# A change to a kernel

A Trainium2 kernel in raw Bass. Each change is traced through the code before it is run; then its result is given, and at the end why.

## The inputs

From the reference program:

~~~python
D_MODEL = 1024
BATCH = 1
SEQ = 1024
DEPTH = 2
DEC_BATCH = 8
DEC_SEQ = 4
PAST_LEN = 1024
PAGE_SIZE = 128
MIX_WIDTH = D_MODEL
HEAD_DIM = 64
RET_HEADS = 4
RET_V = MIX_WIDTH // 4 // RET_HEADS
RET_QK = RET_V // 2
RET_THETA = 10000.0
HG_HEADS = 4
HG_V = MIX_WIDTH // 4 // HG_HEADS
HG_K = HG_V
SWA_HD = HEAD_DIM
SWA_HEADS = (MIX_WIDTH // 2) // SWA_HD
SWA_KV = 2
SWA_GROUP = SWA_HEADS // SWA_KV
WINDOW = 128
SWA_BUF = WINDOW
ROT_DIM = SWA_HD // 4
ROPE_THETA = 500000.0
CHUNK = 128
D_FF = 4 * D_MODEL
ALPHA = (2.0 * DEPTH) ** 0.25
BETA = (8.0 * DEPTH) ** -0.25
LN_EPS = 1e-5
RMS_EPS = 1e-6
IN_SPLITS = (RET_HEADS * RET_QK, RET_HEADS * RET_QK, RET_HEADS * RET_V, RET_HEADS * RET_V,
             HG_HEADS * HG_K, HG_HEADS * HG_K, HG_HEADS * HG_V, HG_HEADS * HG_V,
             SWA_HEADS * SWA_HD, SWA_KV * SWA_HD, SWA_KV * SWA_HD)
V_PARTS = (2, 6, 10)
IN_COLS = sum(IN_SPLITS)
kernel_name = 'hymba_retention_hgrn2_swa_deepnorm_step'
def setup_inputs(seed: int = 0) -> dict:
    key = jax.random.key(seed)
    ks = jax.random.split(key, 20)
    nrm = jax.random.normal
    col_scale = jnp.concatenate([jnp.full((c,), BETA if i in V_PARTS else 1.0, jnp.float32)
                                 for i, c in enumerate(IN_SPLITS)])
    return {
        'x_prompt': nrm(ks[0], (BATCH, SEQ, D_MODEL), jnp.float32),
        'x_sample': nrm(ks[1], (DEC_BATCH, DEC_SEQ, D_MODEL), jnp.float32),
        'state_ret': 0.5 * nrm(ks[2], (DEPTH, DEC_BATCH, RET_HEADS, RET_QK, RET_V), jnp.float32),
        'state_hgrn': 0.5 * nrm(ks[3], (DEPTH, DEC_BATCH, HG_HEADS, HG_K, HG_V), jnp.float32),
        'cache_swa_k': nrm(ks[4], (DEPTH, DEC_BATCH, SWA_BUF, SWA_KV, SWA_HD), jnp.float32),
        'cache_swa_v': nrm(ks[5], (DEPTH, DEC_BATCH, SWA_BUF, SWA_KV, SWA_HD), jnp.float32),
        'w_in': nrm(ks[6], (DEPTH, D_MODEL, IN_COLS), jnp.float32) * (D_MODEL ** -0.5) * col_scale,
        'w_out': nrm(ks[7], (DEPTH, MIX_WIDTH, D_MODEL), jnp.float32) * (MIX_WIDTH ** -0.5) * BETA,
        'swa_sinks': 0.5 * nrm(ks[8], (DEPTH, SWA_HEADS), jnp.float32),
        'hg_lb_raw': 0.1 * nrm(ks[9], (DEPTH, HG_HEADS * HG_K), jnp.float32),
        'hg_norm_w': 1.0 + 0.1 * nrm(ks[10], (DEPTH, HG_V), jnp.float32),
        'ln_mix_g': 1.0 + 0.1 * nrm(ks[11], (DEPTH, D_MODEL), jnp.float32),
        'ln_mix_b': 0.1 * nrm(ks[12], (DEPTH, D_MODEL), jnp.float32),
        'w_up': nrm(ks[13], (DEPTH, D_MODEL, D_FF), jnp.float32) * (D_MODEL ** -0.5),
        'w_down': nrm(ks[14], (DEPTH, D_FF, D_MODEL), jnp.float32) * (D_FF ** -0.5) * BETA,
        'ln_ffn_g': 1.0 + 0.1 * nrm(ks[15], (DEPTH, D_MODEL), jnp.float32),
        'ln_ffn_b': 0.1 * nrm(ks[16], (DEPTH, D_MODEL), jnp.float32),
    }
def setup_inputs(seed=0):
    import zlib
    import numpy as np
    out = dict(_drawn_inputs(seed))
    spreads = {}
    factors = {'swa_sinks': 125.339, 'hg_norm_w': 3.218}
    for name, (base, spread) in spreads.items():
        noise = np.random.default_rng([zlib.crc32(name.encode()), seed]).standard_normal(out[name].shape)
        drawn = base * np.exp(spread * noise) if base else spread * noise
        out[name] = __import__('jax').numpy.asarray(drawn.astype(out[name].dtype))
    for name, factor in factors.items():
        out[name] = (out[name] * factor).astype(out[name].dtype)
    return out
~~~

## The kernel

This version passes the check below. Parts that the changes do not touch are left out, as marked.

~~~python
from contextlib import ExitStack
from typing import NamedTuple
import numpy as np
import concourse.bass as bass
from concourse import mybir
F32 = mybir.dt.float32
F32R = mybir.dt.float32r
I32 = mybir.dt.int32
F8 = mybir.dt.float8e4
ALU = mybir.AluOpType
ACT = mybir.ActivationFunctionType
AX = mybir.AxisListType.X
P = 128
DM = 1024
KT = DM // P
# ... lines 16 to 19 left out
TOK = SEQ + ROWS_S
CHUNKS = SEQ // P
TILES = CHUNKS + 1
# ... lines 23 to 36 left out
LATE_AT = EARLY * P
# ... lines 38 to 51 left out
HALVES = [64, 32, 16, 8, 4, 2, 1]
# ... lines 53 to 57 left out
LEVEL_AT = {4: (4, 0), 5: (4, 256), 6: (5, 0), 0: (5, 256), 1: (0, 0), 2: (0, 256), 3: (3, 256)}
# ... lines 59 to 67 left out
def shape_constants():
# ... lines 69 to 102 left out
    for i, half in enumerate(HALVES):
        blk, off = np.divmod(np.arange(64), half)
        lo = blk * 2 * half
        m = (p[:, None] >= lo[None]) & (p[:, None] < lo[None] + half)
        lev[:, 0, i] = m
        lev[:, 1, i] = m if half < NL else 0
# ... lines 109 to 120 left out
        self.sem, self.names, self.next = sem, names.split(), 0
# ... lines 122 to 125 left out
    def at(self, name, n):
        return n * len(self.names) + (self.names.index(name) + 2)
    def before(self, n):
        return n * len(self.names) + 1
class Chunk(NamedTuple):
    n: object
    w: object
    p: int
    t: object
# ... lines 135 to 140 stand in the diff
UNITS += [(2, f, c) for f in range(2) for c in range(TCH)]
UP_INDEX = {u: i for i, u in enumerate(UNITS)}
# ... lines 143 to 156 left out
    if (step, place) not in PLACES:
# ... lines 158 to 174 left out
DOWN_PRODUCTS = (Down((0, 0), None, (0, 0), None, 1), Down((1, 1), "S1", (0, 0), "T1", 1),
# ... lines 176 to 178 left out
DCH = 4
# ... lines 180 to 193 left out
def build(nc, A):
    ctx = ExitStack()
    with ctx:
        where = [16512]
        def place(name, shape, dt, at):
            n = 4
            for s in shape[1:]:
                n *= s
            assert at + n <= 229344, (name, at + n)
            return nc.alloc_sbuf_tensor_at(name, shape, dt, offset=at), at + n
# ... lines 204 to 236 left out
        X0 = sb.here[0]
# ... lines 238 to 250 left out
        D0 = X0 + 53376
# ... lines 252 to 276 left out
        s_keep, at = place("s_keep", [P, FBLOCKS, 512], F32, u0)
        t_keep, at = place("t_keep", [P, FBLOCKS, WIDTH], F32, at)
# ... lines 279 to 309 left out
        assert D0 == X0 + 53376 and X0 + 142592 <= XEND
        half_at = (69760, 78464)
        half_hi, half_lo, half_raw = ([[place(f"{name}{j}{s}", [P, DCH, w], dt, X0 + half_at[j] + 4 * DCH * w * part)[0]
                                        for s, (_, w) in enumerate(SIDES)] for j in range(2)]
                                      for name, dt, part in (("half_hi", F32R, 1), ("half_lo", F32R, 0), ("half_raw", F32, 0)))
        u_spare, _ = place("u_spare", [P, KT, TOK], F32, u0)
        def half(part, j, s):
            w = SIDES[s][1]
            if j < 2:
                return {"hi": half_hi, "lo": half_lo, "raw": half_raw}[part][j][s][:]
            return {"hi": u_lo, "lo": u_hi, "raw": u_spare}[part][:, :, 512:512 + w // 2]
        sb = region(X0 + 120960)
        xn0 = sb("xn0", [P, DM])
        sb = region(X0 + 125216)
        xin0 = sb("xin0", [P, DM])
        xn_mix = [xn0, sb("xn1", [P, DM])]
        ln_g = sb("ln_g", [P, DM])
        ln_b = sb("ln_b", [P, DM])
        assert sb.here[0] <= XEND
        sb = region(X0 + 104064)
        xn_ffn = [sb(f"xn_f{i}", [P, DM]) for i in range(2)]
        xn = [xn_mix, xn_ffn]
        lng = [ln_g, sb("ln_g_f", [P, DM])]
        lnb = [ln_b, sb("ln_b_f", [P, DM])]
        assert sb.here[0] <= X0 + 120960
        xin = [[xin0, place("xin1", [P, DM], F32, X0 + 98944)[0]],
               [place(f"xin{i}_f", [P, DM], F32, X0 + a)[0] for i, a in enumerate((49152, 138368))]]
        sb = region(D0)
# ... lines 338 to 345 left out
        wl_hi = [place(f"wl_hi{i}", [P, KT, GROUP_B], F32R, D0 + at)[0] for i, at in enumerate((0, 24576))]
        wl_lo = [place(f"wl_lo{i}", [P, KT, GROUP_B], F32R, D0 + at)[0] for i, at in enumerate((8192, 16384))]
        wl_raw = [place(f"wl_raw{i}", [P, KT, GROUP_B], F32, D0 + at)[0] for i, at in enumerate((8192, 16384))]
        l_flat = place("l_flat", [P, LATE_W], F32, D0 + 32768)[0]
        l_out = [place(f"l_out{i}", [P, 4 * P], F32, X0 + 127008 + 2048 * i)[0] for i in range(2)]
        at = D0 + 16384
        wo_hi = [place(f"wo_hi{i}", [P, KT, P], F32R, at + 8192 * i)[0] for i in range(2)]
# ... lines 353 to 360 stand in the diff
        hb1_at = sb.here[0]
        hb = [hb0, sb("hb1", [P, COLS - 512])]
        hv1_at = sb.here[0]
# ... lines 364 to 385 left out
        assert sb.here[0] <= D0
# ... lines 387 to 421 left out
        s0_r, at = place("s0_r", [P, NB, 64], F32, hb1_at)
        s0_h, at = place("s0_h", [P, 2, NB, 64], F32, at)
        spT, at = place("spT", [P, 2, P], F32, at)
        spN, at = place("spN", [P, 2, P], F32, at)
# ... lines 426 to 436 left out
        parts, _ = place("parts", [P, 512], F32, r_qx_at)
        assert p1 <= mc0 and sb.here[0] <= mc0, (p1, sb.here[0], mc0)
        ps = ctx.enter_context(nc.psum_tensor("ps", [P, 8, 512], F32))
# ... lines 440 to 446 left out
        x0_in = [sem(f"x0_in{t}") for t in range(TILES)]
# ... lines 448 to 457 left out
        sd = Steps(sem("split_dve"), "lo")
# ... lines 459 to 475 left out
        wo_in = [sem(f"wo_in{i}") for i in range(2)]
        wo_hi_done = sem("wo_hi_done")
        wo_lo_done = sem("wo_lo_done")
        out_ready = sem("out_ready")
        out_free = sem("out_free")
# ... lines 481 to 529 left out
        cd = Steps(sem("cat_dve"), "lo")
# ... lines 531 to 536 left out
        dpe = Steps(sem("decode_pe"), "ckT s T w o parts st_r")
        dd = Steps(sem("decode_dve"), "zx x0 x1 s mx m nm sk den rden p0 p1 T o0 o1 r hm h")
        da = Steps(sem("decode_act"), "ck e0 e1 sk T w o0 o1 parts")
# ... lines 540 to 556 left out
        def prompt_chunk(l, i, p):
            return Chunk(n=l * TILES + (i * 2 + p), w=l * CHUNKS + (i * 2 + p), p=p, t=i * 2 + p, rows=P,
                         loads=l * (5 - p) + (i + 1), prompt=True)
        def chunk_at(l, t):
            if not 0 <= t < TILES:
                return None
            return prompt_chunk(l, t // 2, t % 2) if t < CHUNKS else decode_chunk(l)
        def decode_chunk(l):
            return Chunk(n=l * TILES + CHUNKS, w=(l + 1) * CHUNKS, p=0, t=CHUNKS, rows=ROWS_S, loads=(l + 1) * 5,
# ... lines 566 to 570 left out
        def norm_no(l, which, t):
            return (2 * l + which) * TILES + pos(l, which, t)
# ... lines 573 to 577 left out
        def split_no(l, which, t):
            return TILES + norm_no(l, which, t)
# ... lines 580 to 582 left out
        def res_banks(l, which, t):
            if which:
                return 0 if l + 1 == DEPTH and pos(l, which, t) == TILES - 1 else 6
# ... lines 586 to 590 left out
        def stored(l, v):
            return 16 * (v // NHO + 1)
        def late_block(v):
# ... lines 594 to 599 stand in the diff
            return SEVENS * l + b - PLAIN
        def product_done(l, b, i, s):
            return UPS * l + len(UNITS) + 2 * NPROD * (b - PLAIN) + 2 * i + s + 1
# ... lines 603 to 654 left out
        def _(sp):
# ... lines 656 to 705 left out
            def load_x(l, which, t):
                n, p, rows = norm_no(l, which, t), pos(l, which, t) % 2, tile_rows(t)
                if pos(l, which, t) >= 2:
                    sp.wait_ge(nq.sem, nq.at("g", n - 2))
                    sp.wait_ge(na.sem, na.at("sq", n - 2))
                src = "x"
                if l or which:
                    src = "y"
                    before = (l, 0) if which else (l - 1, 1)
                    sp.wait_ge(y_out[pos(*before, t) % 2], y_stores(*before, t))
                sp.dma_start(xin[which][p][0:rows, :], A[src][t * P:t * P + rows, :]).then_inc(x_in[p], 16)
# ... lines 717 to 720 left out
            def load_ln(l, which):
                sp.dma_start(lng[which][:], A[("ln_mix_g", "ln_ffn_g")[which]][l:l + 1, :].broadcast_to([P, DM])).then_inc(ln_in, 16)
                sp.dma_start(lnb[which][:], A[("ln_mix_b", "ln_ffn_b")[which]][l:l + 1, :].broadcast_to([P, DM])).then_inc(ln_in, 16)
            def load_wo(l, s):
                n, j = 16 * l + s, s % KT
                cols = slice(j * P, (j + 1) * P)
                if s == 0:
                    sp.wait_ge(late_ready, UNITS_B * (l + 1))
# ... lines 729 to 740 stand in the diff
                if b == 2:
                    sp.wait_ge(wu_hi_done, 4 * l + 1)
# ... lines 743 to 775 left out
            def load_wd(l, n):
# ... lines 777 to 791 left out
                if j < 3:
                    sp.dma_start(wd_part("raw", j), src).then_inc(wd_in[j], 16)
# ... lines 794 to 879 left out
            def mix(l):
                first, n7 = l * TILES, l * TILES + CHUNKS - 1
                def next_h(t):
                    sp.wait_ge(rp.sem, rp.at("kc", first + t - 2))
                    sp.wait_ge(rv.sem, rv.at("v", first + t - 2))
                    sp.wait_ge(gg.sem, gg.at("s1", first + t - 2))
                    load_h(t, t % 2, tile_rows(t))
                def next_v(t):
                    sp.wait_ge(mpe.sem, mpe.at("st", first + t - 2))
# ... lines 889 to 948 left out
                load_x(l, 0, 0)
# ... lines 950 to 958 left out
                sp.wait_ge(rp.sem, rp.at("kc", l * TILES + CHUNKS))
                sp.wait_ge(rv.sem, rv.at("v", l * TILES + CHUNKS))
                for b in range(NB):
                    rows = slice(NL * b, NL * b + NL)
                    sp.dma_start(A["s_swa_k"][bass.ds(l, 1), b, WIN - NL:WIN, :], rot_k[rows, :, :])\
# ... lines 964 to 969 stand in the diff
                for pr in range(2):
                    sp.dma_start(A["s_state_hgrn"][bass.ds(l, 1), :, 2 * pr:2 * pr + 2, :, :]
                                 .rearrange("l b j k v -> (j k) (l b) v"), s0_h[:, pr, :, :]).then_inc(decode_out, 16)
            def attend_out(l):
                sp.wait_ge(phase_end, 4 * (2 * l + 2))
                sp.wait_ge(kv_out, (l + 1) * 32)
                sp.wait_ge(state_out, (l + 1) * 128)
# ... lines 977 to 985 stand in the diff
                load_wo(l, 13)
                load_x(l, 0, 3)
# ... lines 988 to 990 left out
                load_wo(l, 14)
                load_x(l, 0, 4)
                store_y(l, 0, 2)
                load_wo(l, 15)
                load_x(l, 0, 5)
# ... lines 996 to 998 left out
            def feed(l):
                load_x(l, 0, 6)
                load_x(l, 0, 7)
                store_y(l, 0, 4)
                store_y(l, 0, 5)
                load_x(l, 0, 8)
# ... lines 1005 to 1087 left out
            for t in range(4, TILES):
# ... lines 1089 to 1096 left out
        def _(pe):
# ... lines 1098 to 1108 left out
            def input_tile(t):
                pe.wait_ge(x0_in[t], 16)
                if t >= 2:
                    pe.wait_ge(sa.sem, sa.at("hi", t - 2))
                    pe.wait_ge(sd.sem, sd.at("lo", t - 2))
                split_tile(t, x0[t], tile_rows(t), 6 * (t % 2))
            def back(l, which, t):
                rows, banks = tile_rows(t), res_banks(l, which, t)
                n = norm_no(l, which, t)
                if which:
                    pe.wait_ge(down_free, piece_free(l, LAST - 1, 1 if t < 4 else 3))
                    if t in (0, 1):
                        pe.wait_ge(down_free, piece_free(l, LAST, 1))
# ... lines 1122 to 1128 stand in the diff
                    pe.wait_ge(sa.sem, sa.at("hi", split_no(l, which, 3)))
                    pe.wait_ge(sd.sem, sd.at("lo", split_no(l, which, 3)))
                elif banks and n:
                    pe.wait_ge(nd.sem, nd.at("res", n - (2 if t == 6 and not which else 1)))
                for k in range(KT):
                    last = transpose(ps[0:rows, banks + k // 4, (k % 4) * P:(k % 4 + 1) * P],
                                     acc(k, t * P, t * P + rows, which), P)
                last.then_inc(npe.step("T"), 1)
            def again(l, which, t):
                n, m, k = norm_no(l, which, t), split_no(l, which, t), pos(l, which, t)
                pe.wait_ge(nq.sem, nq.at("b", n))
                if k:
                    pe.wait_ge(sa.sem, sa.at("hi", m - 1))
                    pe.wait_ge(sd.sem, sd.at("lo", m - 1))
                elif which:
                    pe.wait_ge(down_free, piece_free(l, LAST - 1, 3))
                if which and k == len(SPLIT_AT):
                    pe.wait_ge(down_free, piece_free(l, LAST, 1))
                if t == 4 and not which:
                    pe.wait_ge(nd.sem, nd.at("res", n + 1))
                split_tile(m, xn[which][k % 2], tile_rows(t), split_banks(l, which, t))
            def proj_unit(l, G, j):
# ... lines 1151 to 1158 left out
                if G == 0:
                    m = split_no(l - 1, 1, t) if l else t
                    pe.wait_ge(sd.sem, sd.at("lo", m))
# ... lines 1162 to 1165 left out
                hi, lo = (wi_first_hi, wi_first_lo) if l and not G else (wi_hi[q], wi_lo[q])
# ... lines 1167 to 1173 left out
            def late_unit(l, v):
                (G, b), n = late_block(v), UNITS_B * l + v
                cols, tok = slice(b * P, b * P + P), slice(LATE_AT, TOK)
# ... lines 1177 to 1182 left out
                hi, lo = wl_hi[G % 2], wl_lo[G % 2]
# ... lines 1184 to 1218 left out
            def mix(l):
# ... lines 1220 to 1243 left out
                def heads_keys(c):
                    pe.wait_ge(gp.sem, gp.at("kst", c.n))
                    if not c.prompt:
                        pe.wait_ge(cd.sem, cd.before(c.n))
# ... lines 1248 to 1250 left out
                def heads_weights(c, f):
# ... lines 1252 to 1257 left out
                    for i in LEVEL_ORDER if c.prompt else (1, *DECODE_LEVELS):
                        bank, at = LEVEL_AT[i]
# ... lines 1260 to 1275 left out
                        if i == 3:
                            pe.wait_ge(cd.sem, cd.before(c.n))
# ... lines 1278 to 1363 left out
                def decode_heads_out(c):
# ... lines 1365 to 1377 left out
                    last.then_inc(dpe.step("parts"), 1)
# ... lines 1379 to 1385 left out
                    pe.wait_ge(da.sem, da.at("parts", l))
# ... lines 1387 to 1407 left out
                def window_weights(c, h, wave):
# ... lines 1409 to 1415 left out
                    for i, head in enumerate(WAVES[wave]):
                        for s in range(2):
                            e = 2 * i + s
                            bank = ((4, 5), (1, 3))["AB".index(wave)][e // 4]
# ... lines 1420 to 1465 left out
                def dense(step, place):
# ... lines 1467 to 1469 left out
                    for unit in out:
                        out_unit(l, unit, unit, slice(0, 512))
                def mix_step(step):
                    g, f, h = chunk_at(l, step + 1), chunk_at(l, step), chunk_at(l, step - 1)
                    if f:
                        front_transposes(f, chunk_at(l, step - 2))
# ... lines 1476 to 1481 stand in the diff
                        front_scores(f, h, "A")
                        front_ret(f, h)
# ... lines 1484 to 1503 left out
                    if step == 4:
                        late_turn(l, UNITS_B - 1)
# ... lines 1506 to 1511 stand in the diff
                dense(-1, "q")
                for step in range(TILES + 1):
# ... lines 1514 to 1530 stand in the diff
                last.then_inc(out_ready, 1)
            def attend_out(l):
# ... lines 1533 to 1547 stand in the diff
                if i in (0, 2, 12, 15):
                    pe.wait_ge(wu_hi_done, 4 * l + b + f + 1)
                    pe.wait_ge(wu_lo_done, 4 * l + b + f + 1)
                if b == 0 and f == 0:
                    pe.wait_ge(sd.sem, sd.at("lo", split_no(l, 0, (3, 5, 8)[c])))
                if i >= 3:
                    pe.wait_ge(up_free, len(UNITS) * l + i - 2)
                else:
                    pe.wait_ge(out_free, 24 * l + 22 + i)
                tok = slice(C0[c], C0[c] + CW[c])
                cols = slice(f * P, (f + 1) * P)
                hi, lo = (wu1_hi, wu1_lo) if b == 1 else (wu_hi, wu_lo)
                for k in range(KT):
                    last = three(ps[:, 3 + i % 3, 0:CW[c]], hi[:, k, cols], lo[:, k, cols],
# ... lines 1562 to 1569 left out
            def product(l, b, i, s):
# ... lines 1571 to 1578 left out
                if b == PLAIN and i < 4:
                    if i == 0:
                        pe.wait_ge(sa.sem, sa.at("hi", split_no(l, 0, 8)))
                        pe.wait_ge(sd.sem, sd.at("lo", split_no(l, 0, 8)))
# ... lines 1583 to 1593 left out
                for k in range(4):
                    hi, lo = token_part(tokens, k, s)
# ... lines 1596 to 1602 left out
            def down_group(l, g, e, weights, tokens, first, last):
# ... lines 1604 to 1606 left out
                for k in range(DCH):
                    hi, lo = tokens(k)
                    done = three(out, wd_tile("hi", weights, k, d), wd_tile("lo", weights, k, d), hi, lo,
# ... lines 1610 to 1633 left out
            def down_half(l, m, e):
# ... lines 1635 to 1642 left out
                if place == 0:
                    pe.wait_ge(down_free, piece_free(l, LAST - 1, g))
                    if l + 1 < DEPTH and s == 1:
                        pe.wait_ge(sa.sem, sa.at("hi", split_no(l, 1, LAST_ORDER[l][1 + e])))
                        pe.wait_ge(sd.sem, sd.at("lo", split_no(l, 1, LAST_ORDER[l][1 + e])))
                hi, lo = half("hi", m % 3, s), half("lo", m % 3, s)
# ... lines 1649 to 1725 left out
        def _(act):
# ... lines 1727 to 1729 left out
            copy = nc.scalar.copy
            def input_tile(t):
                rows, banks = tile_rows(t), 6 * (t % 2)
                act.wait_ge(spe.sem, spe.at("T", t))
                copy(u_hi[:, :, t * P:t * P + rows], both(ps[:, banks:banks + 2, :])[:, :, 0:rows]).then_inc(sa.step("hi"), 1)
# ... lines 1735 to 1752 left out
            def high(l, which, t):
                rows, banks = tile_rows(t), split_banks(l, which, t)
                act.wait_ge(spe.sem, spe.at("T", split_no(l, which, t)))
                copy(u_hi[:, :, t * P:t * P + rows], both(ps[:, banks:banks + 2, :])[:, :, 0:rows]).then_inc(sa.step("hi"), 1)
            def split_wi(l, G):
# ... lines 1758 to 1766 left out
                if l and not G:
                    copy(wi_first_hi[:], wi_first_raw[:]).then_inc(wi_hi_done, 1)
                elif n == 0:
                    copy(wi_hi[0][:, 0:4], wi_raw[:, 0:4]).then_inc(half_hi_done, 1)
                    copy(wi_hi[0][:, 4:8], wi_raw[:, 4:8]).then_inc(wi_hi_done, 1)
                else:
                    copy(wi_hi[q][:], wi_raw[:]).then_inc(wi_hi_done, 1)
            def store_unit(l, G, j):
# ... lines 1775 to 1778 left out
                copy(h_out[v % NHO][:], ps[:, 2 + v % 4, 0:GROUP]).then_inc(proj_free, 1)
            def split_late(l, G):
# ... lines 1781 to 1788 left out
                copy(wl_hi[G % 2][:], wl_raw[G % 2][:]).then_inc(wl_hi_done, 1)
            def flatten_late(l, v):
                n = UNITS_B * l + v
                act.wait_ge(late_ready, n + 1)
                copy(l_flat[:], ps[:, 6 + v % 2, 0:LATE_W]).then_inc(late_flat, 1)
            def rows_late(l, v):
# ... lines 1795 to 1799 left out
                copy(l_out[n % 2][0:ROWS_S, w:w + P], ps[0:ROWS_S, 6 + v % 2, w:w + P]).then_inc(late_free, 1)
# ... lines 1801 to 1836 left out
            def mix(l):
                def gates_sigmoid(c):
# ... lines 1839 to 1847 left out
                    copy(g_q[:], ps[:, 0, 256:512].rearrange("p (a b) -> p a b", a=2)).then_inc(gh.step("q"), 1)
# ... lines 1849 to 1858 left out
                def front_copies(c):
                    act.wait_ge(tpe.sem, tpe.at("r", c.n))
                    act.wait_ge(rd.sem, rd.at("qi", c.n))
                    copy(r_kT[:], ps[:, 1, P:2 * P]).then_inc(ga.step("kTr"), 1)
                    copy(s_kT[:, c.p, :], ps[:, 1, 2 * P:3 * P]).then_inc(ga.step("kTs"), 1)
                    act.wait_ge(tpe.sem, tpe.at("q", c.n))
                    copy(s_qT[:], ps[:, 2, :].rearrange("p (a b) -> p a b", a=4)).then_inc(ga.step("qT"), 1)
# ... lines 1866 to 1873 left out
                def heads_square(c):
                    rows = c.rows
                    if not c.prompt:
                        act.wait_ge(dpe.sem, dpe.at("parts", l))
                        copy(parts[:], ps[:, 1, :]).then_inc(da.step("parts"), 1)
# ... lines 1879 to 1898 left out
                def window_weights(c):
                    act.wait_ge(wpe.sem, wpe.at("TA", c.w))
                    copy(probT[:, 0].rearrange("p k g s c -> p k (g s c)"), ps[:, 4:6, :]).then_inc(wa.step("TA"), 1)
                    act.wait_ge(wpe.sem, wpe.at("TB", c.w))
                    for kv, name in enumerate(("TB0", "TB")):
                        copy(probT[:, 1, kv].rearrange("p g s c -> p (g s c)"), ps[:, 1 + 2 * kv, :]).then_inc(wa.step(name), 1)
# ... lines 1905 to 1908 left out
                def decode_keys(c):
                    act.wait_ge(dpe.sem, dpe.at("ckT", l))
                    copy(ckT[:], both(ps[:, 4:6, :])).then_inc(da.step("ck"), 1)
# ... lines 1912 to 1917 left out
                def decode_window(c):
# ... lines 1919 to 1924 left out
                    copy(s_prob[:, :, 0:P], ps[:, 5, 0:256].rearrange("p (a b) -> p a b", a=2)).then_inc(da.step("w"), 1)
                    act.wait_ge(dpe.sem, dpe.at("o", l))
                    for kv in range(2):
                        d = slice(64 * kv, 64 * kv + 64)
                        src = ps[d, 4, 0:256].rearrange("p (b kv g l) -> p kv g b l", b=NB, kv=2, g=4)[:, kv]
                        copy(u_hi[d, 4:8, SEQ:TOK].rearrange("p g (b l) -> p g b l", b=NB), src)\
                            .then_inc(da.step(f"o{kv}"), 1)
# ... lines 1932 to 1961 left out
                        window_exps(f, "A")
# ... lines 1963 to 2001 left out
                for step in range(TILES + 1):
                    mix_step(step)
            def split_wo(l, s):
                n, q = 16 * l + s, s % 2
                act.wait_ge(wo_in[q], 48 * (8 * l + s // 2 + 1))
# ... lines 2007 to 2017 stand in the diff
                if b == 2:
                    act.wait_ge(wu_in[0], 16 * (2 * l + 2))
                    act.wait_ge(up_ready, up_no(l, 0, 1, 2) + 1)
                    for f in range(2):
                        cols = slice(f * P, f * P + P)
                        copy(wu_hi[:, :, cols], wu_raw[:, :, cols]).then_inc(wu_hi_done, 1)
                    return
                hi, raw = ((wu_hi, wu_raw), (wu1_hi, wu1_raw))[b]
                act.wait_ge(wu_in[b], 16 * ((2 - b) * l + 1))
                copy(hi[:], raw[:]).then_inc(wu_hi_done, 1)
            def split_wd(l, n):
# ... lines 2029 to 2036 left out
                src = s_keep[:, DCH * c:DCH * c + DCH, :] if kind in ("S1", "S2") else wd_part("raw", j)
                copy(wd_part("hi", j), src).then_inc(wd_hi_done, 1)
            def hid_high(l, n):
# ... lines 2040 to 2048 left out
                copy(hid_hi[j][:], src).then_inc(hid_hi_done, 1)
            def half_high(l, m):
                s = LAST_SIDES[l][m // DCHUNKS]
                act.wait_ge(half_in[m % 3], half_landed(l, m))
                copy(half("hi", m % 3, s), half("raw", m % 3, s)).then_inc(hid_hi_done, 1)
            def first_down(l, g):
                act.wait_ge(down_ready, step_done(l, DCHUNKS - 1, g))
                copy(quarter_of(0, 0, g), piece_of(g)).then_inc(down_free, 1)
            def attend_out(l):
                act.wait_ge(state_out, (l + 1) * 128)
                act.wait_ge(kv_out, (l + 1) * 32)
                act.wait_ge(cache_out, (l + 1) * (16 * (2 + 2 * NB)))
# ... lines 2061 to 2070 stand in the diff
                        split_wu(l, j // 5)
            def rectify(l, b, f, c):
                n = up_no(l, b, f, c)
# ... lines 2074 to 2079 left out
            def side_high(l, s, m):
                act.wait_ge(tv[s].sem, tv[s].at(m.lower(), l))
                copy(t_hi[s][m][:], t_raw[s][m][:]).then_inc(ta[s].step(m), 1)
            def weight_high(l, b, i):
# ... lines 2084 to 2091 left out
                copy(wq_hi[m][:], w_quarter(m)).then_inc(wq_hi_done, 1)
            def first_product(l, b, s):
# ... lines 2094 to 2098 left out
                copy(v1[s][:], ps[:, bank_of(l, b, 0, s), 0:w]).then_inc(xa.step(f"v{s}"), 1)
# ... lines 2100 to 2200 left out
        def _(dve):
# ... lines 2202 to 2231 left out
            def input_tile(t):
# ... lines 2233 to 2235 left out
                v.tensor_tensor(u_lo[:, :, tok], both(ps[:, banks:banks + 2, :])[:, :, 0:rows], u_hi[:, :, tok],
                                ALU.subtract).then_inc(sd.step("lo"), 1)
# ... lines 2238 to 2246 left out
            def center(l, which, t):
# ... lines 2248 to 2251 left out
                if n >= 2:
                    before = y_stores(l, which, t) - 16
# ... lines 2254 to 2259 stand in the diff
            def norm(l, which, t):
                n, p, rs = norm_no(l, which, t), pos(l, which, t) % 2, slice(0, tile_rows(t))
                to = xn[which][p]
# ... lines 2263 to 2267 left out
            def low(l, which, t):
# ... lines 2269 to 2271 left out
                v.tensor_tensor(u_lo[:, :, tok], both(ps[:, banks:banks + 2, :])[:, :, 0:rows], u_hi[:, :, tok], ALU.subtract)\
                    .then_inc(sd.step("lo"), 1)
# ... lines 2274 to 2288 left out
            def project(l):
                if not l:
# ... lines 2291 to 2297 left out
                    for t in range(4, TILES):
# ... lines 2299 to 2319 left out
            def mix(l):
# ... lines 2321 to 2364 left out
                def heads_weights(c):
# ... lines 2366 to 2375 left out
                    for i in LEVEL_ORDER if c.prompt else DECODE_LEVELS:
                        half = HALVES[i]
# ... lines 2378 to 2380 left out
                        bank, at = LEVEL_AT[i]
# ... lines 2382 to 2390 left out
                def front_levels(c):
# ... lines 2392 to 2409 left out
                    for i in range(NLEV) if c.prompt else DECODE_LEVELS:
                        half = HALVES[i]
# ... lines 2412 to 2414 left out
                        v.tensor_tensor(to[:, :, half:], gb[:, :, half:], mid, ALU.subtract).then_inc(gd.step(f"ar{i}"), 1)
# ... lines 2416 to 2448 left out
                def decode_queries(c):
# ... lines 2450 to 2452 left out
                    for kv in range(2):
                        d = slice(64 * kv, 64 * kv + 64)
                        v.tensor_copy(qxs[d, :, kv, :, :],
                                      ps[d, 2, :].rearrange("p (g t) -> p g t", g=4)[:, :, 0:ROWS_S]
                                      .rearrange("p g (b l) -> p b g l", b=NB)).then_inc(dd.step(f"x{kv}"), 1)
# ... lines 2458 to 2534 left out
                def decode_window(c):
                    dve.wait_ge(dpe.sem, dpe.at("T", l))
                    v.tensor_copy(spT[:], ps[:, 4, 0:256].rearrange("p (a b) -> p a b", a=2)).then_inc(dd.step("T"), 1)
                    for kv in range(2):
                        d = slice(64 * kv, 64 * kv + 64)
                        dve.wait_ge(da.sem, da.at(f"o{kv}", l))
                        src = ps[d, 4, 0:256].rearrange("p (b kv g l) -> p kv g b l", b=NB, kv=2, g=4)[:, kv]
                        tok = (d, slice(4, 8), slice(SEQ, TOK))
                        v.tensor_tensor(u_lo[tok].rearrange("p g (b l) -> p g b l", b=NB), src,
                                        u_hi[tok].rearrange("p g (b l) -> p g b l", b=NB), ALU.subtract)\
                            .then_inc(dd.step(f"o{kv}"), 1)
# ... lines 2546 to 2550 left out
                def heads_low(c):
                    dve.wait_ge(ca.sem, ca.at("hi", c.n))
                    tok = slice(c.t * P, c.t * P + c.rows)
                    v.tensor_tensor(u_lo[:, 0:4, tok], ps[:, 3, :].rearrange("p (k c) -> p k c", c=P)[:, :, 0:c.rows],
                                    u_hi[:, 0:4, tok], ALU.subtract).then_inc(cd.step("lo"), 1)
# ... lines 2556 to 2636 left out
            def side_t1(l, s):
                S, raw, tmp = tv[s], t_raw[s]["T1"], t_tmp[s]["T1"]
                dve.wait_ge(sd.sem, sd.at("lo", split_no(l, 0, 8 if s else 3)))
# ... lines 2640 to 2643 left out
            def side_t2(l, s):
                S, raw = tv[s], t_raw[s]["T2"]
# ... lines 2646 to 2649 left out
            def side_t3(l, s):
                if s:
                    dve.wait_ge(y_out[0], y_stores(l, 0, 8))
                S, raw, tmp = tv[s], t_raw[s]["T3"], t_tmp[s]["T3"]
# ... lines 2654 to 2657 left out
            def side_t4(l, s):
                if s:
                    dve.wait_ge(y_out[1], y_stores(l, 0, 7))
                S, raw = tv[s], t_raw[s]["T4"]
# ... lines 2662 to 2716 left out
            def down_sums(l, n):
                (i, c), j = divmod(n, DCHUNKS), wd_buffer(n)
                ks = slice(DCH * c, DCH * c + DCH)
                kind, raw, keep = DOWN_PRODUCTS[i].w_sum, wd_raw[j][:], s_keep[:, ks, :]
# ... lines 2721 to 2734 left out
                kind, raw, keep = DOWN_PRODUCTS[i].h_sum, hid_raw[n % 3][:], t_keep[:, ks, :]
# ... lines 2736 to 2740 left out
                elif kind == "T2":
                    dve.wait_ge(hid_lo_done, hid_no(l, DCHUNKS * H_SUMS[0] + c))
                    v.tensor_tensor(keep, raw, keep, ALU.subtract).then_inc(hid_sum_done, 1)
                elif kind == "T4":
                    dve.wait_ge(hid_sum_done, hid_summed(l, DCHUNKS * H_SUMS[1] + c))
                    v.tensor_tensor(raw, raw, keep, ALU.subtract).then_inc(hid_sum_done, 1)
                elif kind == "T3":
                    dve.wait_ge(t_keep_in[c], 16 * (2 * l + 2))
                    v.tensor_tensor(raw, raw, keep, ALU.subtract).then_inc(hid_sum_done, 1)
# ... lines 2750 to 2757 left out
                v.tensor_tensor(half("lo", m % 3, s), half("raw", m % 3, s), half("hi", m % 3, s), ALU.subtract)\
# ... lines 2759 to 2919 left out
        def _(pool):
            g_ = nc.gpsimd
            for S in (rp, rv, gp, zp, dp):
                pool.sem_inc(S.sem, 1)
            def mix(l):
                def rotate(c):
# ... lines 2926 to 2940 left out
                    g_.tensor_tensor(rb[:, :, 0, :], xr[:, :, 1, :], sin, ALU.mult).then_inc(rp.step("rb0"), 1)
                    g_.tensor_tensor(rb[:, :, 1, :], xr[:, :, 0, :], sin, ALU.mult).then_inc(rp.step("rb1"), 1)
                    pool.wait_ge(rp.sem, rp.at("rb1", n))
                    g_.tensor_tensor(rr[:, :, 0, :], ra[:, :, 0, :], rb[:, :, 0, :], ALU.subtract).then_inc(rp.step("r0"), 1)
                    g_.tensor_tensor(rr[:, :, 1, :], ra[:, :, 1, :], rb[:, :, 1, :], ALU.add).then_inc(rp.step("r1"), 1)
# ... lines 2946 to 2952 left out
                    g_.tensor_tensor(rope_sb[:, :, 0, :], xs[:, :, 8:16], sin, ALU.mult).then_inc(rp.step("sb0"), 1)
                    g_.tensor_tensor(rope_sb[:, :, 1, :], xs[:, :, 0:8], sin, ALU.mult).then_inc(rp.step("sb1"), 1)
# ... lines 2955 to 2968 left out
                def values(c, h):
# ... lines 2970 to 2979 left out
                    g_.tensor_copy(s_v[:, p, :], x[:, SV:SV + P]).then_inc(rv.step("v"), 1)
                def levels(c, h):
                    n, p = c.n, c.p
                    pool.wait_ge(ga.sem, ga.at("ka", n))
                    g_.tensor_tensor(g_ka[:], g_k[:], g_ka[:], ALU.mult).then_inc(gp.step("kst"), 1)
# ... lines 2985 to 2991 left out
                    for i in LEVEL_ORDER if c.prompt else DECODE_LEVELS:
                        half = HALVES[i]
# ... lines 2994 to 3010 left out
                    g_.tensor_tensor(g_qe[:], g_q[:], g_eb[p][:], ALU.mult).then_inc(gp.step("qe"), 1)
# ... lines 3012 to 3016 left out
                def heads(c):
                    n, p, rows = c.n, c.p, c.rows
                    if not c.prompt:
                        bm = cst("bm").rearrange("p (b t) -> p b t", b=NB)
                        pool.wait_ge(dpe.sem, dpe.at("s", l))
                        g_.memset(qm_h[:], 0.0).then_inc(dp.step("zh"), 1)
# ... lines 3023 to 3032 left out
                        g_.memset(qm_r[:], 0.0).then_inc(dp.step("zr"), 1)
# ... lines 3034 to 3041 left out
                        g_.tensor_tensor(kdm[0:rows], r_kd[p][0:rows].rearrange("p a b -> p (a b)").unsqueeze(1)
# ... lines 3043 to 3045 left out
                        for j in range(2):
                            g_.tensor_tensor(ksm[0:rows, j], g_kt[0:rows, j, :].unsqueeze(1).broadcast_to([rows, NB, P]),
                                             tb, ALU.mult).then_inc(dp.step(f"ks{j}"), 1)
# ... lines 3049 to 3075 left out
                g_.memset(s_v[:, 1, :], 0.0).then_inc(zp.step("v"), 1)
                rotate(chunk_at(l, 0))
                for step in range(TILES + 1):
                    mix_step(step)
            def split_late(l, G):
                pool.wait_ge(wl_hi_done, GROUPS_B * l + G + 1)
                g_.tensor_tensor(wl_lo[G % 2][:], wl_raw[G % 2][:], wl_hi[G % 2][:], ALU.subtract)\
# ... lines 3083 to 3089 stand in the diff
                        cols = slice(f * P, f * P + P)
                        pool.wait_ge(wu_hi_done, 4 * l + 3 + f)
                        g_.tensor_tensor(wu_lo[:, :, cols], wu_raw[:, :, cols], wu_hi[:, :, cols], ALU.subtract)\
# ... lines 3093 to 3095 left out
                raw, hi, lo = ((wu_raw, wu_hi, wu_lo), (wu1_raw, wu1_hi, wu1_lo))[b]
                g_.tensor_tensor(lo[:], raw[:], hi[:], ALU.subtract).then_inc(wu_lo_done, 1)
            def weight_low(l, b, i):
                m = PRODUCTS[i][0]
                pool.wait_ge(wq_hi_done, NPROD * seven_no(l, b) + i + 1)
                g_.tensor_tensor(wq_lo[m][:], w_quarter(m), wq_hi[m][:], ALU.subtract).then_inc(wq_lo_done, 1)
            def split_wd(l, n):
                (i, c), j = divmod(n, DCHUNKS), wd_buffer(n)
                src = s_keep[:, DCH * c:DCH * c + DCH, :] if DOWN_PRODUCTS[i].w_sum in ("S1", "S2") else wd_part("raw", j)
                pool.wait_ge(wd_hi_done, wd_no(l, n))
                g_.tensor_tensor(wd_part("lo", j), src, wd_part("hi", j), ALU.subtract).then_inc(wd_lo_done, 1)
# ... lines 3107 to 3126 left out
INPUTS = ("state_ret", "state_hgrn", "w_in", "w_out", "hg_lb_raw", "hg_norm_w", "ln_mix_g", "ln_mix_b", "w_up",
# ... lines 3128 to 3139 left out
    arrays, A = {}, {}
# ... lines 3141 to 3143 left out
        A[name] = nc.dram_tensor(f"in_{name}", value.shape, mybir.dt.from_np(value.dtype), kind="ExternalInput").ap()
# ... lines 3145 to 3148 left out
        A[name] = nc.dram_tensor(f"out_{name}", shape, F32, kind="ExternalOutput").ap()
# ... lines 3150 to 3159 left out
~~~

## The check

Each version is built for the chip and then run in the instruction-level simulator with its race detector on. The run must end, and the outputs must be finite and agree with the reference within bounds. A version can fail by a data race, a semaphore race, a deadlock, NaN or inf, wrong values, a read of memory that it has not written, or a refusal by the build. The simulator fills memory that was never written with NaN and refuses most reads of bytes that still belong to an earlier tile.

## Change 1, to the kernel above

~~~diff
--- before.py
+++ after.py
@@ -135,6 +135,8 @@
     rows: int
     loads: object
     prompt: bool
+HALVES_O = [(0, 0), (1, 0), (0, 1), (1, 1)] + [(j, h) for j in range(2, DM // 128) for h in range(2)]
+OUT_NO = {jh: DM // 128 + i for i, jh in enumerate(HALVES_O)}
 UNITS = [(0, 0, 0), (0, 1, 0), (1, 0, 0), (1, 1, 0), (0, 0, 1), (0, 1, 1), (1, 0, 1), (1, 1, 1),
          (0, 0, 2), (0, 1, 2), (1, 0, 2), (1, 1, 2)]
 PLAIN = 3
@@ -353,8 +355,12 @@
         wo_lo = [place(f"wo_lo{i}", [P, KT, P], F32R, at + 8192 * i + 4096)[0] for i in range(2)]
         wo_in_lo = [place(f"wo_in_lo{i}", [P, KT, P], F32, at + 8192 * i + 4096)[0] for i in range(2)]
         wo_apart = [place("wo_raw0", [P, KT, P], F32, X0 + 49152)[0], place("wo_raw1", [P, KT, P], F32, D0 + 33280)[0]]
+        wo_ahead = [place(f"wo_ahead{i}", [P, KT // 2, P], F32, at)[0] for i, at in enumerate((X0 + 129312, D0 + 32768))]
         def wo_raw(s):
-            return wo_in_lo[s % 2] if s < KT + 2 else wo_apart[s % 2]
+            if s == KT + 2:
+                return [(wo_ahead[i][:], slice(4 * i, 4 * i + 4)) for i in range(2)]
+            raw = wo_in_lo[s % 2] if s < KT + 2 else wo_apart[s % 2]
+            return [(raw[:], slice(0, KT))]
         sb = region(X0)
         hb0 = sb("hb0", [P, COLS - 512])
         hv0 = sb("hv0", [P, 512])
@@ -594,6 +600,10 @@
             return v // LATE, v % LATE
         def late_stored(n):
             return 32 * (n // 2 + 1)
+        def out_bank(unit):
+            return 6 + unit % 2 if unit < KT + 2 else 3 + (unit + 2) % 3
+        def half_tok(half):
+            return slice(512 + 272 * half, 784 + 272 * half)
         def up_no(l, b, f, c):
             return UPS * l + UP_INDEX[b, f, c]
         def seven_no(l, b):
@@ -729,12 +739,14 @@
                 elif 2 <= s < KT + 2:
                     sp.wait_ge(out_ready, 24 * l + s - 1)
                 elif s >= KT + 2:
-                    sp.wait_ge(wo_hi_done, n - 1)
-                    sp.wait_ge(wo_lo_done, n - 1)
-                raw, S = wo_raw(s), wo_in[s % 2]
-                sp.dma_start(raw[:, 0:4, :], A["w_out"][l, 0:512, cols].rearrange("(k p) c -> p k c", p=P)).then_inc(S, 16)
+                    done = n if s == KT + 3 else n - 1
+                    sp.wait_ge(wo_hi_done, done)
+                    sp.wait_ge(wo_lo_done, done)
+                parts, S = wo_raw(s), wo_in[s % 2]
+                first, second = (parts[0][0][:, 0:4, :], parts[0][0][:, 4:8, :]) if len(parts) == 1 else (parts[0][0], parts[1][0])
+                sp.dma_start(first, A["w_out"][l, 0:512, cols].rearrange("(k p) c -> p k c", p=P)).then_inc(S, 16)
                 for kv in range(2):
-                    sp.dma_start(raw[64 * kv:64 * kv + 64, 4:8, :],
+                    sp.dma_start(second[64 * kv:64 * kv + 64, :, :],
                                  A["w_out"][l, 512 + 256 * kv:768 + 256 * kv, cols].rearrange("(g d) c -> d g c", d=64))\
                       .then_inc(S, 16)
             def load_wu(l, b):
@@ -964,6 +976,7 @@
                       .then_inc(cache_out, 16)
                     sp.dma_start(A["s_swa_v"][bass.ds(l, 1), b, WIN - NL:WIN, :], s_v[rows, 0, :])\
                       .then_inc(cache_out, 16)
+                load_wo(l, KT + 2)
                 sp.wait_ge(dd.sem, dd.at("h", l))
                 sp.dma_start(A["s_state_ret"][bass.ds(l, 1)].rearrange("l b h k v -> (h k) (l b) v"), s0_r[:])\
                   .then_inc(decode_out, 16)
@@ -977,9 +990,8 @@
                 sp.wait_ge(cache_out, (l + 1) * (16 * (2 + 2 * NB)))
                 load_ln(l, 0)
                 load_x(l, 0, 1)
-                load_wo(l, 10)
+                load_x(l, 0, 2)
                 load_wo(l, 11)
-                load_x(l, 0, 2)
                 load_wu(l, 0)
                 load_wo(l, 12)
                 store_y(l, 0, 0)
@@ -1122,7 +1134,7 @@
                     elif 4 <= t < 7:
                         pe.wait_ge(down_free, piece_free(l, LAST, 3))
                 elif t == 0:
-                    pe.wait_ge(out_free, 24 * l + 8)
+                    pe.wait_ge(out_free, 24 * l + 10)
                 elif t == 4:
                     pe.wait_ge(out_free, 24 * (l + 1))
                 if banks == 0 and not which:
@@ -1476,6 +1488,8 @@
                     if h:
                         heads_keys(h)
                         heads_weights(h, f)
+                    if step == TILES:
+                        out_unit(l, KT, KT, half_tok(0))
                     dense(step, "a1")
                     dense(step, "a2")
                     if f and f.prompt:
@@ -1506,6 +1520,8 @@
                     if h:
                         if not h.prompt:
                             decode_states(h)
+                        if step == TILES:
+                            out_unit(l, KT + 1, KT + 1, half_tok(0))
                         heads_transposed(h, f)
                 dense(-1, "p")
                 gate_transposes(chunk_at(l, 0), None, None)
@@ -1514,17 +1530,18 @@
                     mix_step(step)
             def out_unit(l, s, unit, tok):
                 n, q = 24 * l + unit, s % 2
-                if unit == s or unit % 2 == 0:
-                    pe.wait_ge(wo_hi_done, 16 * l + s + 1)
-                    pe.wait_ge(wo_lo_done, 16 * l + s + 1)
+                pe.wait_ge(wo_hi_done, 16 * l + s + 1)
+                pe.wait_ge(wo_lo_done, 16 * l + s + 1)
                 if unit == 0:
                     pe.wait_ge(cd.sem, cd.at("lo", TILES * l + 3))
                     pe.wait_ge(late_free, UNITS_B * (l + 1))
-                elif 2 <= unit < KT:
+                elif unit == KT:
+                    pe.wait_ge(cd.sem, cd.at("lo", TILES * l + 6))
+                if 2 <= unit < KT + 2:
                     pe.wait_ge(out_free, n - 1)
-                elif unit >= KT + 3:
+                elif unit >= KT + 5:
                     pe.wait_ge(out_free, n - 2)
-                bank = 6 + unit % 2 if unit < KT else 3 + (unit + 1) % 3
+                bank = out_bank(unit)
                 for k in range(KT):
                     last = three(ps[:, bank, 0:tok.stop - tok.start], wo_hi[q][:, k, :], wo_lo[q][:, k, :],
                                  u_hi[:, k, tok], u_lo[:, k, tok], k == 0, k == KT - 1)
@@ -1533,15 +1550,15 @@
                 pe.wait_ge(cd.sem, cd.at("lo", TILES * l + CHUNKS))
                 for j in range(KT):
                     for half in range(2):
-                        if j == 0 and half:
+                        if j < 2 and half == 0:
+                            continue
+                        if j == 1:
                             pe.wait_ge(dd.sem, dd.at("h", l))
-                        out_unit(l, KT + j, KT + 2 * j + half, slice(512 + 272 * half, 784 + 272 * half))
-                        if half == 0 and 1 <= j < 4:
+                        out_unit(l, KT + j, OUT_NO[j, half], half_tok(half))
+                        if half and j < 4:
                             back(l, 0, j)
-                        elif half and j == 0:
-                            back(l, 0, 0)
-                    if 1 <= j < 5:
-                        again(l, 0, j - 1)
+                        elif half == 0 and 2 <= j < 6:
+                            again(l, 0, j - 2)
             def up_unit(l, b, f, c):
                 n = up_no(l, b, f, c)
                 i = n - UPS * l
@@ -2007,11 +2024,13 @@
                 if s == 0:
                     act.wait_ge(late_ready, UNITS_B * (l + 1))
                 elif s >= 2:
-                    unit = s - 2 if s - 2 < KT else KT + 2 * (s - 2 - KT) + 1
+                    unit = s - 2 if s - 2 < KT else OUT_NO[s - 2 - KT, 1]
                     act.wait_ge(out_ready, 24 * l + unit + 1)
-                copy(wo_hi[q][:], wo_raw(s)[:]).then_inc(wo_hi_done, 1)
+                for raw, ks in wo_raw(s):
+                    last = copy(wo_hi[q][:, ks, :], raw)
+                last.then_inc(wo_hi_done, 1)
             def collect_out(l, j, unit, tok):
-                bank = 6 + unit % 2 if unit < KT else 3 + (unit + 1) % 3
+                bank = out_bank(unit)
                 act.wait_ge(out_ready, 24 * l + unit + 1)
                 copy(acc(j, tok.start, tok.stop), ps[:, bank, 0:tok.stop - tok.start]).then_inc(out_free, 1)
             def split_wu(l, b):
@@ -2061,10 +2080,14 @@
                 for j in range(KT):
                     if 2 <= j < 6:
                         high(l, 0, j - 2)
-                    collect_out(l, j, KT + 2 * j, slice(512, 784))
+                    if j == 0:
+                        collect_out(l, 0, KT, half_tok(0))
+                        collect_out(l, 1, KT + 1, half_tok(0))
+                    elif j > 1:
+                        collect_out(l, j, OUT_NO[j, 0], half_tok(0))
+                    collect_out(l, j, OUT_NO[j, 1], half_tok(1))
                     if j < 4:
                         root(l, 0, j)
-                    collect_out(l, j, KT + 2 * j + 1, slice(784, 1056))
                     if j + 2 < KT:
                         split_wo(l, KT + j + 2)
                     if j in (2, 5):
@@ -2254,6 +2277,8 @@
                     dve.wait_ge(y_out[p], before)
                 if k >= 2 and (l + 1 < DEPTH or not which):
                     dve.wait_ge(spe.sem, spe.at("T", split_no(l, which, t) - 2))
+                if t == 1 and not which:
+                    dve.wait_ge(wo_lo_done, 16 * l + KT + 3)
                 dve.wait_ge(na.sem, na.at("mean", n))
                 v.scalar_tensor_tensor(out=xn[which][p][rs], in0=xin[which][p][rs], scalar=nmean[rs, p:p + 1],
                                        in1=lng[which][rs], op0=ALU.add, op1=ALU.mult).then_inc(nq.step("g"), 1)
@@ -3083,7 +3108,9 @@
                   .then_inc(wl_lo_done[G in LOW_DVE], 1)
             def split_wo(l, s):
                 pool.wait_ge(wo_hi_done, 16 * l + s + 1)
-                g_.tensor_tensor(wo_lo[s % 2][:], wo_raw(s)[:], wo_hi[s % 2][:], ALU.subtract).then_inc(wo_lo_done, 1)
+                for raw, ks in wo_raw(s):
+                    last = g_.tensor_tensor(wo_lo[s % 2][:, ks, :], raw, wo_hi[s % 2][:, ks, :], ALU.subtract)
+                last.then_inc(wo_lo_done, 1)
             def split_wu(l, b):
                 if b == 2:
                     for f in range(2):
~~~

### Trace

1. Hunks in order.
 - `HALVES_O` and `OUT_NO` number the late-token output units: (0,0)=8, (1,0)=9, (0,1)=10, (1,1)=11, (2,0)=12, (2,1)=13, up to (7,1)=23.
 - `wo_ahead` adds two half buffers [P,4,P] F32 (2048 B each) at X0+129312 and D0+32768; `wo_raw` now returns a list of (AP, k-slice).
 - `out_bank` and `half_tok` are added.
 - sync `load_wo`: new waits, split destination. `load_wo(l, KT+2)` moves from `attend_out` into the end of the mix stores; `load_x(l,0,2)` moves before `load_wo(l,11)`.
 - PE `back` t==0 waits `out_free` 24l+10.
 - PE `mix_step` at step TILES issues units 8 and 9.
 - `out_unit` waits and bank; `attend_out` order.
 - ACT `split_wo`, `collect_out`, `attend_out`.
 - DVE `center` t==1 waits `wo_lo_done`.
 - Pool `split_wo` loops over the parts.

2. Banks. Units 0..9 use 6+unit%2, so 8→6 and 9→7. Unit 10→3+12%3=3, 11→4, 12→5, 13→3, 23→3+25%3=4. Before, unit 8→3+9%3=3 and unit 23→3. The following consumer is `up_unit`, bank 3+i%3, with `pe.wait_ge(out_free, 24 * l + 22 + i)` for i<3. Up i=0 uses bank 3 after 22 collections, that is units 0..21. Bank 3 is last used by unit 22 if 24%3=0: unit 22→3+24%3=3. Does 22 collections cover unit 22? Unit index 22 is the 23rd unit, so no. Recompute: unit 21→3+23%3=5, 22→3, 23→4. Up i=0 targets bank 3 needing unit 22 collected (count 23), yet waits 24l+22. Under the old formula: unit 21→3+22%3=4, 22→5, 23→3. Old i=0 in bank 3 needs unit 23 collected (24), yet waits 22 too. So the count disagrees with the passing code as well, and needs resolving.

3. Resolution of that count. Before `up_unit` i=0 the PE waits other things: `sd.at("lo", split_no(l,0,(3,5,8)[c]))` for b=f=0, c=0, the low split of tile 3. That split follows `again(l,0,3)` and the ACT's `high(l,0,3)`, which the ACT issues at j=5 (`high(l,0,j-2)`). That covers collections only up to j=4. But `back` t==4 waits `out_free` 24*(l+1), and `back(l,0,4)` lies in the left-out feed code, where its place before the up units is not printed. `wu_hi_done` 4l+1 adds the ACT's `split_wu(l, j // 5)` at j==2, again too early; `wu_hi_done` for i==2 is the j==5 one. The deciding place is the feed order, with `back(l,0,4)` needed before or not. Old i=0 needed all 24 units collected, a stronger need than the new one (23). i=1: bank 4, wait 23; old bank 4 last unit 21 (22 needed), new bank 4 last unit 23 (24 needed). i=2: bank 5, wait 24, old unit 22, new unit 21. If `back(l,0,4)` precedes every up unit, all are covered, and such an order on the same in-order queue would meet the old i=0 need. Since i=0 in the passing version needed 24 and the wait gives 22, that earlier PE wait of 24 likely stands in front of i=0; it then stands in front of i=1 also. Closed by `pe.wait_ge(out_free, 24 * (l + 1))`.

4. Out-unit reuse waits. `unit >= KT+5` = 13 waits n-2 = count 24l+unit-2, i.e. units 0..unit-3 collected. Unit 13 in bank 3 needs unit 10 collected (count 11); 13-2=11. Unit 23 waits 21, needs unit 20. Units 2..9 wait n-1: unit 8 waits count 7, units 0..6 collected, and bank 6's last is unit 6. Unit 9 waits 8, unit 7. Collections run in unit order: ACT j=0 collects 8, 9, then 10; j=1 collects 11; j=2 12, 13. `OUT_NO` agrees. Units 10, 11, 12 have no `out_free` wait: banks 3, 4, 5 were last used in mix.

5. Are banks 3, 4, 5 free at units 10..12? PE first waits `cd.at("lo", TILES*l+CHUNKS)`: the decode chunk's `heads_low`, which reads bank 3. Bank 4: `decode_window` DVE reads ps[d,4] and steps `dd o0/o1`; DVE issues that before or after `heads_low`? The old unit 9 in bank 4 (3+10%3=4) waited `dd.at("h", l)`, and old unit 8 in bank 3 went without it. New unit 10 is bank 3, j=0 half 1, without `dd h`; unit 11 (j=1) waits `dd h` and is bank 4. Same mapping of bank to wait. Unit 12, bank 5, follows on the same queue. Closed by `if j == 1:` before `out_unit`.

6. Units 8 and 9 in banks 6 and 7 at step TILES of mix. Who else uses 6/7 then? Other dense units at steps earlier: unit 7 in bank 7 ordered by `out_free`. Are units 0..7 issued by step TILES before "a1"? The `dense` schedule is not printed; unit 8 sits just before `dense(step,"a1")` of the last step. If PLACES still holds units at that step, order would still need unit 7's collection before unit 9 and unit 6's before unit 8: waits `out_free` n-1. A unit 7 issued after unit 8 would break out_ready counting, but `dense` at (TILES, a1) is unseen. `late_turn` also uses 6+v%2, but ends at step 4 and unit 0 waits `late_free`. `LEVEL_AT` uses 0, 3, 4, 5; window waves use 4, 5, 1, 3; decode uses 0 to 5. The old `back(l,0,0)` and residual banks 6 (`res_banks`) wait `out_free` 24l+8, now raised to +10, so units 8, 9 are collected. Closed there.

7. Deadlock question: unit 8 needs the weights of s=8, split when? ACT `split_wo` s=8 waits unit 6 done, s=9 unit 7 done (in mix, since the old attend_out used j+2 for s≥10). `load_wo` s=8, 9 wait `out_ready` 24l+s-1 = 7, 8. These are in the sync mix order, not printed; the old `attend_out` starts sync with `phase_end`, and prints loads only from 10, so 8 and 9 were loaded in mix. Are ACT's splits of 8 and 9 in mix before the ACT needs unit 8's heirs? ACT `attend_out` starts by waiting `state_out` and `cache_out`, and `cache_out` needs the decode stores. `state_out` rests on the sync queue's stores, which depend on heads of the last chunk. If ACT split s=9 were placed in `attend_out`, PE would block at unit 9 before `heads_transposed`, on which `cd lo` and `dd h` may depend. Printed ACT lines show split KT+j+2 only from j=0; s=9 is elsewhere, in lines left out. Rests with unseen lines.

8. PE `wait cd.at("lo", TILES*l+6)` for unit 8: the n=6 chunk (7th) covers tokens 768–895; half_tok(0)=512..784 touches tiles 4, 5, 6. At step TILES (9), f = chunk 9 is None, h = chunk 8; chunk 6 heads were done at step 7. u_hi k=4..7 for attention must also be written for those tokens; `cd lo` covers k 0..3 only. Old attend_out relied on `cd lo` of CHUNKS, with window outputs earlier. For chunk 6 the window part runs in step 6 or 7, and `cd lo` of chunk 6 on DVE comes after; the units in mix 0..7 use the same form for tokens 0..511 with `cd.at("lo", TILES*l+3)`. u_lo is written by DVE, an in-order queue, and the window DVE write of chunk 6 precedes. Is it stated? The lines are left out; unit 0 relies on the same pairing.

9. `load_wo(l, 10)` in mix: waits `wo_hi_done, wo_lo_done` n-1 = 16l+9, units s≤8 split. Why n-1 in the old? From s=12 on, `wo_apart` reuse. Now the destination is `wo_ahead`: X0+129312 (2048 B, to 131360) and D0+32768 = X0+86144 to X0+88192. Who occupies? xin0 at X0+125216..129312; xn1 at 129312..133408. So half 0 lies in xn_mix[1], and its writer `center` t==1 gets `wo_lo_done` 16l+11. Half 2 at D0+32768 is `l_flat`, and wo_raw1 at D0+33280 (to 37376) overlaps D0+33280..34816. `load_wo(11)` into wo_apart[1] now waits `done = n` = 16l+11 for both, so s=10 is split. Closed. `l_flat` readers: PE transposes long past; the sync late waits stand.

10. But X0+129312 during mix: `l_out[i]` at X0+127008 + 2048i, spans 127008..131104. l_out[1] is 129056..131104, overlapping. Its last store DMA precedes? `late_stored` semaphores; late turns end at step 4 (`late_turn(l, UNITS_B-1)`), and the h consumer for the decode chunk needs those stores landed: decode's `load_h` of late tokens presumably waits. And which mix buffers lie at X0+129312 (state, r_, g_ scratch)? `XEND` is ≥X0+142592, the mix region layout is mostly left out (lines 364–385, 387–421 and 426–436). D0+32768 lies after the assertion `sb.here[0] <= D0`, and units' wo_hi at D0+16384..32768 coexist with mix; wo_raw1 at D0+33280 was loaded only in attend_out. What lies at D0+32768..34816 in mix besides l_flat? u_hi/u_lo, acc and constants are unseen. The load is issued after `rp kc` and `rv v` of the decode chunk and its cache stores, with no `phase_end`. The load is placed ahead of the `dd h` wait, while heads of decode run.

11. Race-detector view of l_flat: late flatten ACT writes l_flat; readers PE transposes; the sync queue's order to s=10: `wo_lo_done` 16l+9 → Pool split s=8 → ACT split after unit 6 out_ready, after PE's late work. Ordered through `late_free` waited by PE at unit 0. l_out writes by ACT precede the same ACT's splits; the DMA reading l_out is on the sync queue or another, its landing implied by the h loads' wait. Ordered provided the left-out lines wait.

12. Next, y/x users: X0+129312 and xn1 in the previous phase (l-1 FFN: xin1_f at X0+138368; xn_f lower). xn1 previous readers PE are long done. `wo_lo_done` in `center` t==1 is at DVE; Pool split s=10 needs ACT split s=10, which waits `out_ready` for OUT_NO[0,1]=10, ie PE unit 10. ACT order: j=0 collects 8, 9, 10, root 0, then split_wo 10. Center t=1 follows `na.mean` for t=1: needs ACT? `root(l,0,1)` is at j=1; root waits on nothing of center. PE j order: unit 10, back0; unit 11 (needs s=9), back1; j=2: unit 12 (needs split 10), again 0; unit 13. ACT j=1: collect 11, root 1, split 11. Root(1) needs sums of DVE res for tile 1 from back1; back1 waits `nd res` n-1. DVE order: res0, center0, norm0, res1, center1... No cycle: split 10 needs only unit 10, root 0. `again 0` waits `nq b`, norm 0. Fine. ACT j=2 `high(l,0,0)` precedes collect 12, waiting `spe T` from `again(0)`, which PE issues after unit 12; unit 12 waits none of ACT. ok. `again(1)` in j=3 after unit 14 (`out_free` 12: units to 11), ok. back(3) after unit 15 waits nothing new; ACT j=3: high(1), collect 14, 15, root 3. fine. res_banks: back 0..3 banks 6 or others unchanged; split banks versus back(2): `sd`/`sa` waits are for banks 0 only; order change: formerly back j after half 0 then again j-1; now back(2) (j=2, half 1) follows again(0) and again(1) precedes back(3). Previously: back1, again0, back2, again1: the same sequence. Good.

13. Sync order: s=11 load waits split 10 on Pool, after unit 10; before it load_x 1, 2. load_x t=2 waits `nq g` of n-2 = tile 0's center and `na sq`, placed now before load_wo 11. Center 0 needs root 0 at ACT j=0, and ln loaded: fine. Split 11 on ACT at j=1 waits `wo_in` for 11; its load waits tile 0's center; no tile 1 dependence. `wo_in` count: s=10 → 48*(8l+6), three DMAs each, parity kept. x_in parity: load_x 2 shares x_in[0] with tile 0; fine. xin0 at X0+125216..129312 ends exactly at wo_ahead; ln_g begins 133408. xin[0][1] at 98944 disjoint.

14. wo_hi[0] overwritten by split 10 after unit 10, the last s=8 reader; unit 8 earlier. wo_hi[1] by 11 after unit 11. Two ACT copies, increment on the last only: both on ACT; the Trainium skill describes ACT as strict FIFO, and completion of the last copy follows the first, while a reader of `wo_hi` first half relies on it. Pool's two halves likewise; each Q7 core does its own partitions in order, and the wo_lo consumer waits the last. PE reads after; ordered in the engine's own FIFO.

15. Weighing. Every printed count closes. The riskiest access is the early DMA into X0+129312 and D0+32768 while decode heads still run; the printed names there include `xn1`, `l_out1`, `l_flat`, `wo_raw1`; `xn1` is guarded by `dve.wait_ge(wo_lo_done, 16 * l + KT + 3)` and `wo_raw1` by `done = n if s == KT + 3`. The unprinted mix layout leaves a race as the main danger. The forecast is a pass.

Verdict before the run: it passes the check (chance of passing: 68 in 100).

### Result

The version passed the check. It also gave the right result on a Trainium2 chip.

## Why change 1 passed

A near version failed with a data race:

~~~text
PsumBankConflict: PSUM bank conflict (core 0): Activation READ(ps) and the earlier PE WRITE(ps) both use PSUM bank 6, partitions 0-31, and nothing orders them: the earlier instruction is PE instruction #2668 and engine Activation is only synchronized with PE instructions through #2641.
Prior Instruction I-5107 :  PE Matmult out=[dt.float32@ps_set+3328:[[4096, 128], [1, 128]]] in=[dt.float32@ident_49_set:[[128, 128], [1, 128]], dt.float32@acc_a_74_set+1024:[[4096, 128], [1, 128]]] start_tensor_calc=True stop_tensor_calc=True is_transpose=True tile_size=(128, 128) tile_position=(0, 0) 
[cut]
~~~

From that version to this one:

~~~diff
--- before.py
+++ after.py
@@ -1135,5 +1135,5 @@
                         pe.wait_ge(down_free, piece_free(l, LAST, 3))
                 elif t == 0:
-                    pe.wait_ge(out_free, 24 * l + 8)
+                    pe.wait_ge(out_free, 24 * l + 10)
                 elif t == 4:
                     pe.wait_ge(out_free, 24 * (l + 1))
~~~

Units 8 and 9 now fill banks 6 and 7 during the last mix step: `return 6 + unit % 2 if unit < KT + 2`. ACT empties them later, at j = 0 of its `attend_out`, before unit 10. On PE, `back(l, 0, 0)` follows unit 10 and writes its transposes into banks 6 and 7 (`banks + k // 4`).

PE must therefore not start that residual tile until both units are collected. `pe.wait_ge(out_free, 24 * l + 10)` counts units 0..9. The near version's `24 * l + 8` counted only units 0..7, which was enough while unit 8 sat in bank 3.

The message shows the failure. The PE write `ps_set+3328` is 6 × 512 + 256: bank 6, third 128-column slot, k = 2 in `back`. Its source offset 1024 fits k = 2 of tile 0. That write conflicts with an ACT read of bank 6, likely `collect_out(l, 0, KT, half_tok(0))`, and ACT knows PE only through #2641, before #2668.

The skill's PSUM page says two engines in one bank and quadrant at once raise an error and corrupt reads. Without the wait, unit 8 could also be overwritten before it is collected, so the near version could be harmful on a chip (not run there). This version did run correctly on the chip.

The trace in hindsight. Step 6 decided it: it tied `back(l, 0, 0)` in bank 6 to the wait "raised to +10, so units 8, 9 are collected". The near run shows that this wait is needed.

Step 12 is false in "unit 12 waits none of ACT". Unit 12 has s = 10 and waits `wo_hi_done` at 16l + 11, which ACT raises at the end of j = 0. That comes before ACT's j = 2 wait, so no cycle follows.

Steps 3, 7, 8, 10 and 11 leaned on left-out lines: the feed order, the place of split 9, the mix layout, the late stores. The pass shows no fault there in this run. Step 15 ranked the early DMA as riskiest, while the demonstrated risk was the bank 6 wait.

To carry over. When accumulation units move to other PSUM banks or are issued earlier, recount every wait that frees those banks for their next writer, here `back` at t == 0, against the last unit now held in them.
